# A change to a kernel

A Trainium2 kernel in raw Bass. Each change is traced through the code before it is run; then its result is given, and at the end why.

## The inputs

From the reference program:

~~~python
D_MODEL = 1024
BATCH = 1
SEQ = 256
DEPTH = 2
NORM_EPS = 1e-6
CONV_WIDTH = 4
DN_HEADS = 4
DN_HEAD_DIM = 128
DN_WIDTH = DN_HEADS * DN_HEAD_DIM
DN_CHUNK = 64
MB_HEADS = 4
MB_HEAD_DIM = 128
MB_WIDTH = MB_HEADS * MB_HEAD_DIM
MB_BLOCK = 256
MB_TOP_K = 3
MB_QUERY_BLOCK = 16
MB_SCALE = MB_HEAD_DIM ** -0.5
ROPE_THETA = 500000.0
ROPE_DIMS = MB_HEAD_DIM // 4
LRU_WIDTH = 512
LRU_GROUPS = 8
LRU_GROUP_DIM = LRU_WIDTH // LRU_GROUPS
LRU_C = 8.0
N_BRANCH = 3
FFN_HIDDEN = -(-8 * D_MODEL // (3 * 256)) * 256
IN_SPLIT_WIDTHS = (DN_WIDTH, DN_WIDTH, DN_WIDTH, DN_WIDTH, DN_HEADS, DN_HEADS,
                   MB_WIDTH, MB_WIDTH, MB_WIDTH, LRU_WIDTH, LRU_WIDTH, N_BRANCH * D_MODEL)
IN_COLS = sum(IN_SPLIT_WIDTHS)
kernel_name = 'hybrid_deltanet_moba_rglru_block'
~~~

The reference program's inputs, by name, type and shape:

~~~text
x: float32 [1, 256, 1024]
norm_mix: float32 [2, 1024]
w_in: float32 [2, 1024, 7688]
b_gate: float32 [2, 3072]
dn_conv: float32 [2, 4, 1536]
dn_a_log: float32 [2, 4]
dn_dt_bias: float32 [2, 4]
dn_norm: float32 [2, 128]
dn_out: float32 [2, 512, 1024]
mb_out: float32 [2, 512, 1024]
lru_conv_w: float32 [2, 4, 512]
lru_conv_b: float32 [2, 512]
lru_w_r: float32 [2, 8, 64, 64]
lru_b_r: float32 [2, 512]
lru_w_i: float32 [2, 8, 64, 64]
lru_b_i: float32 [2, 512]
lru_lambda: float32 [2, 512]
lru_out: float32 [2, 512, 1024]
w_o: float32 [2, 1024, 1024]
norm_ffn: float32 [2, 1024]
ffn_in: float32 [2, 1024, 5632]
ffn_down: float32 [2, 2816, 1024]
norm_final: float32 [1024]
~~~

## The kernel

This version passes the check below. Parts that the changes do not touch are left out, as marked.

~~~python
from contextlib import ExitStack
import numpy as np
import concourse.bass as bass
from concourse import mybir
F32 = mybir.dt.float32
F32R = mybir.dt.float32r
I32 = mybir.dt.int32
ALU = mybir.AluOpType
ACT = mybir.ActivationFunctionType
AX = mybir.AxisListType.X
P = 128
D = 1024
T = 256
L = 2
# ... lines 15 to 43 left out
    at = 0
# ... lines 45 to 57 left out
class Signal:
    def __init__(self, sem, name, known):
        self.sem, self.name = sem, name
        self.marks = known.get(name, {})
        self.n, self.new, self.layer = 0, {}, -1
    def up(self, step=None, layer=None):
        self.n += 1
        if step is not None:
            self.mark(step, layer)
        return self.sem, 1
    def mark(self, step, layer=None):
        self.new[self.layer if layer is None else layer, step] = self.n
    def at(self, layer, step):
# ... lines 71 to 77 stand in the diff
            return ctx.enter_context(nc.sbuf_tensor(name, shape, dt))
        def sem(name):
            return ctx.enter_context(nc.semaphore(name))
        raw = sb("raw", [P, RING, HALF])
        whi = sb("whi", [P, RING, HALF], F32R)
        wlo = sb("wlo", [P, RING, HALF], F32R)
        x = sb("x", [P, 2, D])
        ahi = sb("ahi", [P, KT, T], F32R)
        alo = sb("alo", [P, KT, T], F32R)
        proj = sb("proj", [P, NT, T])
        bhi = sb("bhi", [P, 12, T], F32R)
        blo = sb("blo", [P, 12, T], F32R)
        con = sb("con", [P, NCON])
        ident = sb("ident", [P, P])
# ... lines 92 to 98 left out
        inv = sb("inv", [P, 8, P])
        attnT = sb("attnT", [P, 8, P])
        Vb = sb("Vb", [P, 8, HD])
        Kend = sb("Kend", [P, HEADS, HD])
        small = sb("small", [P, 308])
        wab = sb("wab", [P, KT, 16], F32R)
        rab = sb("rab", [P, L, KT, 8])
        bank = [ctx.enter_context(nc.psum_tensor(f"bank{i}", [P, 512], F32)) for i in range(8)]
        loaded_raw = [sem(f"loaded_raw{i}") for i in range(RING)]
        loaded_x = [sem(f"loaded_x{i}") for i in range(2)]
        loaded_final, loaded_ident = sem("loaded_final"), sem("loaded_ident")
        loaded_gb = [sem(f"loaded_gb{i}") for i in range(2)]
# ... lines 111 to 116 stand in the diff
        PO = Signal(sem("gpsimd_done"), "po", known)
        signals = (PE, DV, AC, PO)
        block = ctx.enter_context(nc.Block())
        def c_(name, n=None, p=slice(0, P)):
            return con[p, CON[name]:CON[name] + n]
        def p_(name, i=0, n=1, p=slice(0, P)):
            return par[p, OFF[name] + i:OFF[name] + i + n]
        sm = {}
        at = 0
        for name, n in [("gcol", 8), ("bcol", 8), ("egc", 8), ("gneg", 8), ("mx", 8), ("rs", 8),
                        ("brh", 4), ("bih", 4), ("sp2", 4), ("sp4n", 4), ("nwh", 1), ("anex", 4), ("hr", 2), ("s2r", 2),
                        ("s4", 4), ("wn", 2), ("un", 2), ("v", 12), ("vabs", 12), ("e", 12), ("s", 12), ("s2", 12), ("acc", 12),
# ... lines 129 to 133 left out
        def tiles(t, n, p=slice(0, P)):
            return proj[p, t:t + n, :]
        def flat(ap):
            return ap.rearrange("p a b -> p (a b)")
        def mat(t):
            return flat(tiles(t, 2)).rearrange("p (g c) -> p g c", g=8)
        def wide(t, n):
            return flat(tiles(t, n)).rearrange("p (g c) -> p g c", c=P)
        def over(ap, n):
            return ap.unsqueeze(1).broadcast_to([ap.shape[0], n, ap.shape[1]])
        def each(ap, n):
            return ap.unsqueeze(2).broadcast_to([ap.shape[0], ap.shape[1], n])
# ... lines 146 to 152 stand in the diff
        lower, upper = slice(0, 64), slice(64, 128)
        halves = ((0, lower), (1, upper))
        other = (upper, lower)
        quads = (slice(0, 4), slice(4, 8))
        def b3(i, g):
            return bank[i][:, :].rearrange("p (g c) -> p g c", g=g)
        def ffn_half(f):
            if f < 4:
                return "gu", 0, f
            j, r = divmod(f - 4, 6)
            if j == PAIRS - 1:
                return "dn", j, r
# ... lines 165 to 211 left out
        def _(sp):
            def load(m):
                if m >= RING:
                    sp.wait_ge(*DV.at("w", ("lo", m - RING)))
                sp.dma_start(raw_of(m), wstream[m // 2, :, (m % 2) * HALF:(m % 2 + 1) * HALF]).then_inc(loaded_raw[m % RING], 16)
            sp.dma_start(x[:, 0, :], x_in[:, 0, :]).then_inc(loaded_x[0], 16)
            sp.dma_start(ident[:, :], ident_in).then_inc(loaded_ident, 16)
            sp.dma_start(nrm[:, :], norms).then_inc(loaded_nrm, 16)
            load(0)
            sp.dma_start(x[:, 1, :], x_in[:, 1, :]).then_inc(loaded_x[1], 16)
            for m in range(1, 4):
                load(m)
            sp.dma_start(rab[:, :, :, :], ab_in).then_inc(loaded_ab, 16)
            sp.dma_start(con[:, :], consts).then_inc(loaded_con, 16)
            load(4)
            for l in range(L):
                if l:
                    sp.wait_ge(*DV.at(l - 1, ("mixed", 3)))
                sp.dma_start(par[:, :], params[l]).then_inc(loaded_par, 16)
                for k in range(NH):
                    j, r = divmod(k - 2 * FFN0 - 6, 6)
                    if r == 0 and by_transfer(j):
                        for t in range(2):
                            sp.wait_ge(*DV.at(l, ("hid32", j, t)))
                            for a in range(4):
                                sp.dma_start(turned[j % 2, :, :, t * P + 32 * a:t * P + 32 * a + 32].rearrange("b c r -> c b r"),
                                             proj[32 * a:32 * a + 32, TH + 2 * (j % 2) + t, :].rearrange("c (b r) -> c b r", r=32)).then_inc(written_hid, 16)
                    if r == 1 and by_transfer(j):
# ... lines 240 to 245 stand in the diff
                        if k == (GATE0 + 5, GATE0 + 2)[e] if e < 2 else k == GATE0 + 4 * e + 1:
                            sp.wait_ge(*(DV.at(l, ("gate", e - 2, 1)) if e > 1 else PE.at(l, "o0" if e else ("vn", 1))))
                            sp.dma_start(flat(tiles(GB[e % 2], 2)), gbias[l, e]).then_inc(loaded_gb[e % 2], 16)
                    if l == L - 1 and k == 2 * FFN0:
                        sp.wait_ge(*DV.at(l, ("mixed", 3)))
                        sp.dma_start(flat(tiles(FINAL, 4)), final).then_inc(loaded_final, 16)
            for t, c in ((0, 0), (0, 1), (1, 0), (1, 1)):
                sp.wait_ge(*(DV.at(L, ("out", t)) if c else AC.at(L, ("out", t))))
                sp.dma_start(out[:, t, c * 512:(c + 1) * 512], x[:, t, c * 512:(c + 1) * 512]).then_inc(stored, 16)
            sp.wait_ge(stored, 64)
        @block.tensor
        def _(pe):
# ... lines 258 to 263 left out
            def cols(j):
                return slice(j * P, (j + 1) * P)
# ... lines 266 to 272 left out
            def y_half(l, k, base):
                br, m = (k // 2 - C_IN) % 3, l * NH + k
                for t in range(2):
                    tok = slice(t * P, (t + 1) * P)
                    for i in range(2):
                        kt, col = (k % 2) * 2 + i, slice(i * 512, (i + 1) * 512)
# ... lines 279 to 283 left out
            def by_tokens(l, k, hi, lo, first):
                m = l * NH + k
                for t in range(2):
                    tok = slice(t * P, (t + 1) * P)
                    for c in range(2):
                        dst, col = bank[4 + 2 * t + c][:, :], slice(c * 512, (c + 1) * 512)
# ... lines 290 to 293 left out
            def by_tokens_last(l, k, hi, lo, between):
                for t in range(2):
                    tok = slice(t * P, (t + 1) * P)
                    for h in range(2):
                        m = l * NH + k - 1 + h
                        for c in range(2):
                            dst, col = bank[4 + 2 * t + c][:, :], slice(c * 512, (c + 1) * 512)
# ... lines 301 to 309 left out
            def gate_up_first(l, k, q, between):
                for t in range(2):
                    tok = slice(t * P, (t + 1) * P)
                    for h in range(2):
                        m = l * NH + k - 1 + h
                        for n in range(2):
                            kt, col = 2 * (q - 1 + h) + n, slice(n * 512, (n + 1) * 512)
# ... lines 317 to 331 left out
            def gate_up(l, k, j, q):
                m = l * NH + k
                for t in range(2):
                    tok = slice(t * P, (t + 1) * P)
# ... lines 336 to 338 left out
                    for n in range(2):
                        kt, col = 2 * q + n, slice(n * 512, (n + 1) * 512)
# ... lines 341 to 350 left out
            def turn_hidden(l, j):
                for t in range(2):
                    pe.wait_ge(*DV.at(l, ("hid", j, t)))
                    for f in range(2):
                        ins = pe.transpose(bank[3][:, f * T + t * P:f * T + (t + 1) * P],
                                           proj[:, HID + 2 * (j % 2) + t, f * P:(f + 1) * P], ident[:, :])
                ins.then_inc(*PE.up(("hT", j)))
            def turn_last(l, t):
                pe.wait_ge(*DV.at(l, ("hid", PAIRS - 1, t)))
                for f in range(2):
                    ins = pe.transpose(bank[2 + t][:, f * P:(f + 1) * P],
                                       proj[:, HID + 2 * ((PAIRS - 1) % 2) + t, f * P:(f + 1) * P], ident[:, :])
                ins.then_inc(*PE.up(("hT", PAIRS - 1, t)))
            def down_half(l, k, j, q, t):
                m, b, tok = l * NH + k, 2 * (j % 2) + q, slice(t * P, (t + 1) * P)
                for c in range(2):
                    dst, col = bank[4 + 2 * t + c][:, :], slice(c * 512, (c + 1) * 512)
# ... lines 368 to 407 left out
            def x_transpose(l, step, t):
                for c in range(2):
# ... lines 410 to 415 left out
                    for kt in range(4 * c, 4 * c + 4):
                        col = slice(kt * P, (kt + 1) * P)
                        src = x[:, t, col] if step == "ffn" else flat(tiles(XS + 4 * t, 4))[:, col]
                        ins = pe.transpose(xt_of(kt, t), src, ident[:, :])
                        if kt % 2:
                            ins.then_inc(*PE.up((step, "xT", t, kt // 2)))
            def token_half(l, k, q, t, dst):
                m, tok = l * NH + k, slice(t * P, (t + 1) * P)
                for n in range(2):
                    kt, col = 2 * q + n, slice(n * 512, (n + 1) * 512)
# ... lines 426 to 473 left out
            def turn_mixed(l, hf):
                for t in range(2):
                    pe.wait_ge(*DV.at(l, ("mixf", hf, t)))
                    for f in range(4):
                        ins = pe.transpose(mix_turned(hf, f // 2)[:, (f % 2) * T + t * P:(f % 2) * T + (t + 1) * P],
                                           mix_tiles(t, hf)[:, f * P:(f + 1) * P], ident[:, :])
# ... lines 480 to 482 left out
            def turn(b, j, src):
                return pe.transpose(b3(b + j // 4, 4)[:, j % 4, :], src, ident[:, :])
            def side(l, k):
# ... lines 486 to 491 left out
                if k == 4:
                    pe.wait_ge(loaded_con, 16)
                    pe.wait_ge(*DV.at(l, "abrows"))
                    for m in range(2):
                        ins = exact(bank[3][:, T + 8 * m:T + 8 * m + 8], proj[0:16, AB, m * P:(m + 1) * P], c_("fold", 8, slice(0, 16)))
# ... lines 497 to 518 left out
                if k == 15:
                    pe.wait_ge(*AC.at(l, "dif"))
                    for g in range(8):
                        h, m = divmod(g, 2)
                        tok = proj[:, TK + h, m * P:(m + 1) * P]
                        ins = exact(b3(4 + g // 4, 4)[:, g % 4, :], tok, tok)
                    ins.then_inc(*PE.up("kk"))
                if k == 21:
                    pe.wait_ge(*AC.at(l, "kend"))
                    for g in range(8):
                        h, m = divmod(g, 2)
                        tok = slice(m * P, (m + 1) * P)
                        ins = exact(b3(6 + g // 4, 4)[:, g % 4, :], proj[:, TK + h, tok], proj[:, TQ + h, tok])
# ... lines 532 to 539 left out
                if 19 <= k <= 28:
                    i, part = divmod(k - 19, 2)
                    if part == 0:
                        pe.wait_ge(*DV.at(l, ("level", i)))
                        for g in range(4):
                            for a, pa in halves:
                                exact(b3(4, 8)[pa, g, :], mat(CM)[pa, g, :], Tm[pa, g, :])
                            for a, pa in halves:
                                ins = exact(b3(5, 8)[other[a], 4 + g, :], mat(CM)[pa, 4 + g, :], Tm[pa, 4 + g, :])
                        ins.then_inc(*PE.up(("X", i)))
                    else:
                        pe.wait_ge(*AC.at(l, ("xcopy", i)))
                        for g in range(4):
                            for a, pa in halves:
                                exact(b3(4, 8)[pa, g, :], mat(XM)[pa, g, :], Rm[pa, g, :])
                            for a, pa in halves:
                                ins = exact(b3(5, 8)[pa, 4 + g, :], mat(XM)[other[a], 4 + g, :], Rs[other[a], g, :])
                        ins.then_inc(*PE.up(("RX", i)))
                if k == 29:
                    pe.wait_ge(*DV.at(l, "blocks"))
                    for g in range(8):
                        ins = exact(b3(4, 8)[upper, g, :], mat(N01)[lower, g, :], Tm[lower, g, :])
                    ins.then_inc(*PE.up("XN"))
                if k == 30:
                    pe.wait_ge(*AC.at(l, "xn"))
                    for g in range(8):
                        ins = exact(b3(5, 8)[lower, g, :], mat(XM)[upper, g, :], inv[upper, g, SUB:P])
                    ins.then_inc(*PE.up("corner"))
                if k == 31:
                    pe.wait_ge(*DV.at(l, "rope"))
                    pe.wait_ge(*AC.at(l, "vb"))
                    pe.wait_ge(*AC.at(l, ("mv", 1)))
                    for h in range(HEADS):
# ... lines 573 to 588 stand in the diff
                        exact(d0, vt[:, h, :], pt[:, h, :])
                        exact(d1, vt[:, h, :], pt[:, 4 + 2 * h, :], True, False)
                        ins = exact(d1, vt[:, 4 + h, :], pt[:, 5 + 2 * h, :], False, True)
                    ins.then_inc(*PE.up("pv"))
                if k == 31:
                    pe.wait_ge(*DV.at(l, "inverse"))
                    for h in range(HEADS):
                        ins = exact(b3(7, 4)[:, h, :], inv[:, 2 * h, :], Vb[:, 2 * h, :])
                    ins.then_inc(*PE.up(("vn", 0)))
                if k == 32:
                    pe.wait_ge(*AC.at(l, ("vn", 0)))
                    for h in range(HEADS):
                        ins = exact(b3(5, 4)[:, h, :], Kend[:, h, :], wide(VN0, 2)[:, h, :])
                    ins.then_inc(*PE.up("state"))
                    for h in range(HEADS):
                        ins = exact(b3(4, 4)[:, h, :], attnT[:, 2 * h, :], wide(VN0, 2)[:, h, :])
                    ins.then_inc(*PE.up("o0"))
                if k == 34:
                    pe.wait_ge(*AC.at(l, "state"))
                    pe.wait_ge(*DV.at(l, "masked"))
                    for h in range(HEADS):
                        ins = exact(b3(7, 4)[:, h, :], proj[:, TK + h, P:T], wide(S1, 2)[:, h, :])
                    ins.then_inc(*PE.up("ks"))
                    for h in range(HEADS):
                        ins = exact(b3(6, 4)[:, h, :], proj[:, TQ + h, P:T], wide(S1, 2)[:, h, :])
                    ins.then_inc(*PE.up("qs"))
                if k == 36:
                    pe.wait_ge(*DV.at(l, "w"))
                    for h in range(HEADS):
                        ins = exact(b3(7, 4)[:, h, :], inv[:, 2 * h + 1, :], wide(WB, 2)[:, h, :])
                    ins.then_inc(*PE.up(("vn", 1)))
                if k == 37:
                    pe.wait_ge(*AC.at(l, ("vn", 1)))
# ... lines 622 to 634 stand in the diff
                if k == 42:
                    pe.wait_ge(*DV.at(l, "gated"))
                    for h in range(HEADS):
                        for m in range(2):
                            ins = turn(4, 2 * h + m, wide(OZ, 4)[:, 4 * m + h, :])
                    ins.then_inc(*PE.up("oT"))
            pe.wait_ge(*DV.at(0, "zeros"))
            for i in range(6):
                exact(bank[7][:, :], tmp[:, 0, 0:P], tmp[:, 0, :])
            pe.wait_ge(loaded_ident, 16)
            for l in range(L):
                PE.layer = l
                if l == 0:
                    x_transpose(l, "mix", 0)
                for k in range(NH):
# ... lines 650 to 673 left out
                    elif c < C_IN + C_Y:
                        i = c - C_IN
                        if half == 0:
# ... lines 677 to 681 left out
                            if i == 2:
                                pe.wait_ge(*DV.at(l, "lru_out"))
# ... lines 684 to 701 left out
                    else:
                        f = k - 2 * FFN0
                        kind, j, q = ffn_half(f)
                        if kind == "gu" and j == 0:
                            if q % 2:
                                gate_up_first(l, k, q, lambda: x_transpose(l, "ffn", 1))
                        elif kind == "gu":
# ... lines 709 to 718 left out
        def _(act):
            def hi(m):
# ... lines 721 to 723 left out
                act.copy(whi_of(m), raw_of(m)).then_inc(*AC.up(("hi", m), "w"))
# ... lines 725 to 727 left out
            def x_round(l, step, nidx, t, kts):
                tok = slice(t * P, (t + 1) * P)
# ... lines 730 to 769 left out
            def wab_hi(l):
                if l == 0:
                    act.wait_ge(loaded_ab, 16)
                act.copy(wab[:, :, 0:8], rab[:, l, :, :]).then_inc(*AC.up("wabh"))
# ... lines 774 to 794 left out
            def side(l, k):
# ... lines 796 to 808 left out
                if k == 12:
                    act.wait_ge(*PE.at(l, "gbc"))
                    for g in range(8):
                        act.activation(wide(E1, 4)[:, g, :], b3(4 + g // 4, 4)[:, g % 4, :], ACT.Identity, bias=sm["gneg"][:, g:g + 1]).then_inc(*AC.up("dif"))
                    act.activation(sm["egc"], sm["gcol"], ACT.Exp).then_inc(*AC.up())
                if k == 13:
                    act.wait_ge(*PO.at(l, "causal"))
                    act.activation(wide(E1, 4), wide(E1, 4), ACT.Exp).then_inc(*AC.up("decays"))
                if k in (13, 21):
                    name, b, turned = ("ssk", 6, "kT") if k == 13 else ("ssq", 2, "qT")
                    act.wait_ge(*PE.at(l, turned))
                    for g in range(8):
                        act.activation(wide(SQJ, 4)[:, g, :], b3(b + g // 4, 4)[:, g % 4, :], ACT.Square,
                                       accum_out=sm[name][:, g:g + 1]).then_inc(*AC.up())
                    AC.mark(name)
                if k == 16:
                    act.wait_ge(*DV.at(l, "decay"))
                    for h in range(HEADS):
                        act.activation(Kend[:, h, :], b3(6 + h // 2, 4)[:, 2 * h % 4, :], ACT.Copy, scale=wide(E1, 4)[:, 2 * h, P - 1:P]).then_inc(*AC.up("kend"))
                if 20 <= k <= 29 and k % 2 == 0:
                    act.wait_ge(*DV.at(l, ("level", (k - 20) // 2)))
                    for a, pa in halves:
                        act.copy(Rs[other[a], :, :], Rm[pa, 4:8, :]).then_inc(*AC.up())
                    act.wait_ge(*PE.at(l, ("X", (k - 20) // 2)))
                    for b, gs in enumerate(quads):
                        act.copy(mat(XM)[:, gs, :], b3(4 + b, 8)[:, gs, :]).then_inc(*AC.up(("xcopy", (k - 20) // 2)))
                if k == 30:
                    act.wait_ge(*PE.at(l, "XN"))
                    act.copy(mat(XM)[upper, :, :], b3(4, 8)[upper, :, :]).then_inc(*AC.up("xn"))
                if k == 33:
                    act.wait_ge(*PE.at(l, "state"))
                    act.copy(flat(tiles(S1, 2)), bank[5][:, :]).then_inc(*AC.up("state"))
                if k == 29:
                    act.wait_ge(*PE.at(l, "vT"))
                    act.wait_ge(*DV.at(l, "vsc"))
                    for g in range(8):
                        act.activation(Vb[:, g, :], b3(2 + g // 4, 4)[:, g % 4, :], ACT.Copy, scale=sm["vsc"][:, g:g + 1]).then_inc(*AC.up("vb"))
                if k in (AT[6] + 2, AT[7] + 2, AT[8] + 2, AT[9] + 2, AT[14] + 2, AT[15] + 2):
                    c = CHUNK[k // 2 - 1]
                    act.wait_ge(*PE.at(l, ("bulk", k - 1)))
                    act.copy(flat(tiles(2 * c, 2)), in_bank(c)[:, :]).then_inc(*AC.up(("in", c)))
                if k == MV0 + 4:
                    for t in range(2):
                        act.wait_ge(*PE.at(l, ("mv", t)))
                        act.copy(flat(tiles(VTOK + 2 * t, 2)), bank[6 + t][:, :]).then_inc(*AC.up(("mv", t)))
                if k == 33:
                    act.wait_ge(*DV.at(l, "rowmax"))
                    pr = flat(tiles(PR, 6))
                    for g in range(8):
                        a, b = (g * P, g * P + P) if g < 4 else (512 + (g - 4) * T, 512 + (g - 3) * T)
                        act.activation(pr[:, a:b], pr[:, a:b], ACT.Exp, bias=sm["mx"][:, g:g + 1], scale=HD ** -0.5,
                                       accum_out=sm["rs"][:, g:g + 1]).then_inc(*AC.up())
                    AC.mark("exp")
# ... lines 862 to 872 stand in the diff
                    AC.mark("mbhi")
                if k == 4:
                    for t in range(2):
                        act.wait_ge(*PE.at(l, ("z", t)))
                        act.activation(flat(tiles(ZT + 2 * t, 2)), bank[4 + t][:, :], ACT.Tanh, scale=0.5).then_inc(*AC.up(("tz", t)))
# ... lines 878 to 884 stand in the diff
                        act.activation(proj[:, dst + t, :], bank[2 + t // 2][:, (t % 2) * T:(t % 2 + 1) * T], ACT.Tanh,
                                       bias=sm[bias][:, t:t + 1], scale=0.5).then_inc(*AC.up())
                    AC.mark("tanh_i" if k == 41 else "tanh_r")
                if k == 39:
                    for m in range(2):
                        if m:
                            act.wait_ge(*DV.at(l, "o1"))
                        for h in range(HEADS):
# ... lines 893 to 904 stand in the diff
                                       bias=sm["sp2"][:, t:t + 1], scale=sm["sp2"][:, t:t + 1]).then_inc(*AC.up())
                    AC.mark("a0")
                if k == 43:
# ... lines 908 to 923 stand in the diff
                    e = (k - GATE0 - 5) // 4
                    act.wait_ge(*DV.at(l, ("gate", e, 1)))
                    act.activation(tiles(TG + 4 * e, 4), tiles(TG + 4 * e, 4), ACT.Tanh, scale=0.5).then_inc(*AC.up(("gate", e)))
                if k in (68, 74):
                    hf = (k - 68) // 6
                    act.wait_ge(*PE.at(l, ("mixT", hf)))
                    for i in range(2):
                        q = 2 * hf + i
                        act.activation(flat(ahi[:, 2 * q:2 * q + 2, :]), mix_turned(hf, i)[:, :], ACT.Copy, scale=0.5).then_inc(*AC.up(("mixhi", q)))
                if k == 2 * FFN0:
                    ffn_norm(l)
                for j in range(PAIRS):
# ... lines 936 to 942 left out
                    if k == 2 * FFN0 + ffn_turned(j):
# ... lines 944 to 947 left out
                        act.copy(flat(bhi[:, 2 * (j % 2):2 * (j % 2) + 2, :]), hid_turned(j)).then_inc(*AC.up(("hidhi", j)))
            def last_group(l):
# ... lines 950 to 954 left out
                def hidhi(t):
                    act.wait_ge(*PE.at(l, ("hT", j, t)))
                    act.copy(bhi[:, 2 * (j % 2):2 * (j % 2) + 2, t * P:(t + 1) * P],
# ... lines 958 to 961 left out
                act.copy(flat(bhi[:, 2 * ((j - 1) % 2):2 * ((j - 1) % 2) + 2, :]), hid_turned(j - 1)).then_inc(*AC.up(("hidhi", j - 1)))
# ... lines 963 to 991 left out
        def _(dv):
            def step(ins, name=None):
                ins.then_inc(*DV.up(name))
                return DV.n
            def settle(back=0):
                dv.wait_ge(*DV.last(back))
# ... lines 998 to 1041 left out
            def x_add(l, step_name, k, t, c):
                dv.wait_ge(*PE.at(l - 1 if step_name == "mix" else l, ("acc", k, t, c)))
                cols = slice(c * 512, (c + 1) * 512)
                step(dv.tensor_tensor(x[:, t, cols], bank[4 + 2 * t + c][:, :], x[:, t, cols], ALU.add), (step_name, "x", t, c))
            def x_split(l, name, nidx, t, kts):
                tok = slice(t * P, (t + 1) * P)
# ... lines 1048 to 1106 left out
            def last_update():
# ... lines 1108 to 1114 left out
                step(dv.tensor_scalar(tiles(FINAL, 4), tiles(FINAL, 4), ROOT, None, ALU.mult), "final")
# ... lines 1116 to 1125 left out
            def side(l, k):
# ... lines 1127 to 1174 left out
                if k == 5:
                    for t in range(2):
                        dv.wait_ge(*AC.at(l, ("tz", t)))
                        step(dv.scalar_tensor_tensor(out=flat(tiles(TZ + 2 * t, 2)), in0=flat(tiles(ZT + 2 * t, 2)), scalar=1.0,
                                                     in1=bank[4 + t][:, :], op0=ALU.add, op1=ALU.mult), ("zs", t))
                if k == 15:
# ... lines 1181 to 1188 left out
                    step(dv.tensor_tensor(wide(E1, 4), wide(E1, 4), each(sm["kb"], P), ALU.mult), "decay")
# ... lines 1190 to 1193 left out
                if k == 17:
                    dv.wait_ge(*PE.at(l, "kk"))
                    dv.wait_ge(*DV.at(l, "decay"))
                    for b in range(2):
                        gs = slice(4 * b, 4 * b + 4)
                        for a, pa in halves:
                            cs = slice(SUB * a, SUB * a + SUB)
                            step(dv.tensor_tensor(mat(NC)[pa, gs, :], b3(4 + b, 4)[pa, :, cs], wide(E1, 4)[pa, gs, cs], ALU.mult))
                    for b in range(2):
                        gs = slice(4 * b, 4 * b + 4)
                        step(dv.tensor_tensor(mat(N01)[lower, gs, :], b3(4 + b, 4)[lower, :, SUB:P], wide(E1, 4)[lower, gs, SUB:P], ALU.mult), "n01")
# ... lines 1205 to 1211 left out
                if k == 22:
                    dv.wait_ge(*PE.at(l, "qk"))
                    for b in range(2):
                        gs = slice(4 * b, 4 * b + 4)
                        step(dv.tensor_tensor(attnT[:, gs, :], b3(6 + b, 4), wide(E1, 4)[:, gs, :], ALU.mult), "attn")
                if 20 <= k <= 29:
# ... lines 1218 to 1222 left out
                    elif i < 4:
                        dv.wait_ge(*PE.at(l, ("RX", i)))
                        for b, gs in enumerate(quads):
                            step(dv.tensor_tensor(Rm[:, gs, :], Rm[:, gs, :], b3(4 + b, 8)[:, gs, :], ALU.subtract))
                        settle()
                        step(dv.transpose(flat(Tm[:, :, :]), flat(Rm[:, :, :])), ("level", i + 1))
                    else:
                        dv.wait_ge(*PE.at(l, ("RX", i)))
                        for a, pa in halves:
                            for b, gs in enumerate(quads):
                                step(dv.tensor_tensor(inv[pa, gs, SUB * a:SUB * a + SUB], Rm[pa, gs, :], b3(4 + b, 8)[pa, gs, :], ALU.subtract))
# ... lines 1234 to 1237 left out
                if k == 31:
                    dv.wait_ge(*PE.at(l, "corner"))
                    step(dv.tensor_scalar(inv[lower, :, SUB:P], b3(5, 8)[lower, :, :], -1.0, None, ALU.mult), "inverse")
                if k == 35:
# ... lines 1242 to 1244 left out
                    for h in range(HEADS):
                        step(dv.scalar_tensor_tensor(out=wide(WB, 2)[:, h, :], in0=b3(7, 4)[:, h, :], scalar=sm["n1"][:, h:h + 1],
                                                     in1=Vb[:, 2 * h + 1, :], op0=ALU.mult, op1=ALU.add), "w")
                if k == 38:
                    dv.wait_ge(*PE.at(l, "qs"))
                    for h in range(HEADS):
                        step(dv.tensor_scalar(wide(O1, 2)[:, h, :], b3(6, 4)[:, h, :], sm["egc"][:, 2 * h + 1:2 * h + 2], None, ALU.mult))
                    dv.wait_ge(*PE.at(l, "o1"))
                    settle()
                    step(dv.tensor_tensor(flat(tiles(O1, 2)), flat(tiles(O1, 2)), bank[5][:, :], ALU.add), "o1")
# ... lines 1255 to 1259 left out
                if k == 41:
                    settle()
                    for m in range(2):
                        for h in range(HEADS):
                            step(dv.scalar_tensor_tensor(out=wide(OZ, 4)[:, 4 * m + h, :], in0=wide(O1, 2)[:, h, :] if m else b3(4, 4)[:, h, :],
                                                         scalar=sm["ro"][:, 2 * h + m:2 * h + m + 1], in1=wide(TZ, 4)[:, 4 * m + h, :],
# ... lines 1266 to 1271 left out
                if k in (13, 21):
# ... lines 1273 to 1276 left out
                    r, s = (tiles(t, 4, slice(0, 32)) for t in (TMQ if k == 13 else TMK, ROT))
                    step(dv.stream_shuffle(s, r, [(i + 16) % 32 for i in range(32)]), ("shuffle", k == 21))
                if k in (14, 23):
                    r = tiles(TMQ if k == 14 else TMK, 4, slice(0, 32))
                    dv.wait_ge(*DV.at(l, ("shuffle", k == 23)))
                    step(dv.tensor_tensor(r, r, over(c_("cos", 256, slice(0, 32)), 4), ALU.mult))
                if k in (16, 25):
                    s = tiles(ROT, 4, slice(0, 32))
                    dv.wait_ge(*DV.at(l, ("shuffle", k == 25)))
                    step(dv.tensor_tensor(s, s, over(c_("sin", 256, slice(0, 32)), 4), ALU.mult), ("cossin", k == 25))
                if k in (19, 28):
                    r, s = (tiles(t, 4, slice(0, 32)) for t in (TMQ if k == 19 else TMK, ROT))
                    dv.wait_ge(*DV.at(l, ("cossin", k == 28)))
                    step(dv.tensor_tensor(r, r, s, ALU.add), "rope")
                if k == 32:
                    dv.wait_ge(*PE.at(l, "scores"))
                    pr = flat(tiles(PR, 6))
                    p0 = pr[:, 0:512].rearrange("p (h k) -> p h k", h=4)
                    step(dv.tensor_tensor(p0, b3(6, 4), over(c_("causal", 128), 4), ALU.add))
                    for b in range(2):
                        p1 = pr[:, 512 + 512 * b:1024 + 512 * b].rearrange("p (h k) -> p h k", h=2)
                        s1 = bank[2 + b][:, :].rearrange("p (h k) -> p h k", h=2)
                        step(dv.tensor_copy(p1[:, :, 0:P], s1[:, :, 0:P]))
                        step(dv.tensor_tensor(p1[:, :, P:T], s1[:, :, P:T], over(c_("causal", 128), 2), ALU.add), "masked")
                if k == 33:
                    pr = flat(tiles(PR, 6))
                    p0 = pr[:, 0:512].rearrange("p (h k) -> p h k", h=4)
                    dv.wait_ge(*DV.at(l, "masked"))
                    step(dv.tensor_reduce(sm["mx"][:, 0:4], p0, AX, ALU.max))
                    step(dv.tensor_reduce(sm["mx"][:, 4:8], pr[:, 512:1536].rearrange("p (h k) -> p h k", h=4), AX, ALU.max))
                    settle()
                    step(dv.tensor_scalar(sm["mx"], sm["mx"], -(HD ** -0.5), None, ALU.mult), "rowmax")
                if k == 34:
                    dv.wait_ge(*AC.at(l, "exp"))
                    step(dv.reciprocal(sm["rs"], sm["rs"]))
                    settle()
                    pr = flat(tiles(PR, 6))
                    p0 = pr[:, 0:512].rearrange("p (h k) -> p h k", h=4)
# ... lines 1315 to 1321 stand in the diff
                                              flat(bhi[:, 4 + 2 * i:6 + 2 * i, :]), ALU.subtract), "mb_out")
                if k in (AT[12] + 2, AT[13] + 2):
                    c = CHUNK[k // 2 - 1]
                    dv.wait_ge(*AC.at(l, ("xtap", c - 12)))
                    conv(l, [in_bank(c)[:, i * T:(i + 1) * T] for i in range(2)], [proj[:, XC + 2 * (c - 12) + i, :] for i in range(2)],
                         [OFF["conv"] + TAPS * (2 * c - 12 + i) for i in range(2)], ("xc", c - 12))
                if k == 43:
# ... lines 1329 to 1364 stand in the diff
                if k > GATE0 and (k - GATE0) % 4 == 0 and (k - GATE0) // 4 <= 6:
                    e = (k - GATE0) // 4 - 1
                    dv.wait_ge(loaded_gb[e % 2], 16 * (3 * l + e // 2 + 1))
                    for t in range(2):
                        dv.wait_ge(*PE.at(l, ("gate", e, t)))
                        step(dv.tensor_tensor(gate_tiles(e, t), gate_bank(e, t)[:, :], flat(tiles(GB[e % 2], 2)), ALU.add), ("gate", e, t))
                c = k // 2 - 1 - C_IN
                if k % 2 == 0 and 0 <= c < C_Y:
                    hf, br = divmod(c, 3)
# ... lines 1374 to 1379 stand in the diff
                    if br:
                        for t in range(2):
                            settle(1)
                            step(dv.tensor_tensor(mix_tiles(t, hf), mix_tiles(t, hf), gate_tiles(e, t), ALU.add), ("mixf", hf, t))
                if k in (68, 74):
                    hf = (k - 68) // 6
                    for i in range(2):
                        q = 2 * hf + i
                        dv.wait_ge(*AC.at(l, ("mixhi", q)))
                        step(dv.scalar_tensor_tensor(out=flat(alo[:, 2 * q:2 * q + 2, :]), in0=mix_turned(hf, i)[:, :], scalar=0.5,
                                                     in1=flat(ahi[:, 2 * q:2 * q + 2, :]).bitcast(F32), op0=ALU.mult, op1=ALU.subtract),
                             ("mixed", q))
                if k == 2 * FFN0:
                    ffn_update(l)
                for j in range(PAIRS):
# ... lines 1395 to 1405 left out
                    if k == 2 * FFN0 + ffn_turned(j):
                        b = slice(2 * (j % 2), 2 * (j % 2) + 2)
# ... lines 1408 to 1410 left out
            def last_group(l):
# ... lines 1412 to 1419 left out
                def hidden(t):
                    b, tok = slice(2 * (j % 2), 2 * (j % 2) + 2), slice(t * P, (t + 1) * P)
# ... lines 1422 to 1426 left out
                b = slice(2 * ((j - 1) % 2), 2 * ((j - 1) % 2) + 2)
# ... lines 1428 to 1441 left out
            step(dv.tensor_scalar(mixw, mixw, ROOT, None, ALU.mult), "norms")
# ... lines 1443 to 1460 left out
        def _(po):
            for l in range(L):
                PO.layer = l
                po.wait_ge(*AC.at(l, "dif"))
                po.affine_select(wide(E1, 4), wide(E1, 4), [[0, 8], [1, P]], ALU.is_ge, -1e4, base=0, channel_multiplier=-1).then_inc(*PO.up("causal"))
# ... lines 1466 to 1490 left out
def kernel(x, norm_mix, w_in, b_gate, dn_conv, dn_a_log, dn_dt_bias, dn_norm, dn_out, mb_out,
           lru_conv_w, lru_conv_b, lru_w_r, lru_b_r, lru_w_i, lru_b_i, lru_lambda, lru_out,
# ... lines 1493 to 1495 left out
    A = np.asarray
# ... lines 1497 to 1501 left out
    ys = np.stack([A(dn_out), A(mb_out), A(lru_out)], 1).reshape(L, 3, 4, P, 2, 512)
# ... lines 1503 to 1537 left out
    nm, nf = tiled(norm_mix, KT), tiled(norm_ffn, KT)
    norms = np.concatenate([w[l] for l in range(L) for w in (nm, nf)], 1)
    gbias = np.ascontiguousarray(np.broadcast_to(A(b_gate).reshape(L, 6, 1, 512), (L, 6, P, 512)))
    final = np.broadcast_to(A(norm_final)[None, :], (P, D))
    ab = win[:, :, 2048:2056].reshape(L, KT, P, 8).transpose(2, 0, 1, 3)
    xs = A(x).reshape(2, P, D).transpose(1, 0, 2)
    arrays = {"stream_dram": stream, "params_dram": par, "gbias_dram": gbias, "consts_dram": _constants(),
              "norms_dram": np.ascontiguousarray(norms), "final_dram": np.ascontiguousarray(final),
              "x_dram": np.ascontiguousarray(xs), "ident_dram": np.eye(P, dtype=np.float32),
              "ab_dram": np.ascontiguousarray(ab)}
    known = {}
    for _ in range(3):
# ... lines 1550 to 1555 stand in the diff
    y = np.asarray(r.results[0]["out_dram"])
    return np.ascontiguousarray(y.transpose(1, 0, 2)).reshape(1, T, D)
~~~

## The check

Each version is built for the chip and then run in the instruction-level simulator with its race detector on. The run must end, and the outputs must be finite and agree with the reference within bounds. A version can fail by a data race, a semaphore race, a deadlock, NaN or inf, wrong values, a read of memory that it has not written, or a refusal by the build. The simulator fills memory that was never written with NaN and refuses most reads of bytes that still belong to an earlier tile.

## Change 1, to the kernel above

~~~diff
--- before.py
+++ after.py
@@ -71,7 +71,7 @@
         return self.sem, self.marks.get((layer, step), 1)
     def last(self, back=0):
         return self.sem, self.n - back
-def build(nc, wstream, params, gbias, consts, norms, final, x_in, ident_in, ab_in, turned, out, known):
+def build(nc, wstream, params, gbias, consts, norms, final, x_in, ident_in, ab_in, turned, probs, out, known):
     ctx = ExitStack()
     with ctx:
         def sb(name, shape, dt=F32):
@@ -111,6 +111,7 @@
         loaded_con, loaded_nrm, loaded_par, loaded_ab = (sem(n) for n in ("loaded_con", "loaded_nrm", "loaded_par", "loaded_ab"))
         stored = sem("stored")
         written_hid, loaded_hid = sem("written_hid"), sem("loaded_hid")
+        written_probs, loaded_probs = sem("written_probs"), sem("loaded_probs")
         PE = Signal(sem("tensor_done"), "pe", known)
         DV = Signal(sem("vector_done"), "dv", known)
         AC = Signal(sem("scalar_done"), "ac", known)
@@ -146,7 +147,7 @@
         ROT, AB, E1, NC, N01, CM, XM = 48, 44, 36, 40, 42, 44, 46
         SQJ, XS = 52, 36
         PR, PT, VTOK = 48, 54, 8
-        S1, WB, VN0, VN1, O1, OJ, OZ, ZT = 36, 16, 18, 38, 20, 8, 4, 4
+        S1, WB, VN0, VN1, O1, OJ, OZ, ZT = 36, 16, 18, 38, 20, 24, 4, 4
         XC, TR, TI, A0, UU, HS = 12, 8, 0, 24, 20, 12
         MIX, GB = 0, (16, 18)
         JUNK, FINAL, XW = 44, TZ, 8
@@ -240,6 +241,16 @@
                         sp.wait_ge(written_hid, 128 * hid_count(l, j))
                         sp.dma_start(proj[:, HID + 2 * (j % 2):HID + 2 * (j % 2) + 2, :],
                                      turned[j % 2].rearrange("(f b) c t -> (b c) f t", f=2)).then_inc(loaded_hid, 16)
+                    if k == 38:
+                        sp.wait_ge(*DV.at(l, "probs32"))
+                        for a in range(4):
+                            for b in range(4):
+                                sp.dma_start(probs[b].rearrange("c (g q) -> c g q", q=P)[:, :, 32 * a:32 * a + 32],
+                                             flat(tiles(PT, 6, slice(32 * a, 32 * a + 32))).rearrange("c (g k) -> c g k", k=P)[:, :, 32 * b:32 * b + 32]
+                                             ).then_inc(written_probs, 16)
+                    if k == 40:
+                        sp.wait_ge(written_probs, 256 * (l + 1))
+                        sp.dma_start(flat(tiles(PR, 6)), probs.rearrange("b c n -> (b c) n")).then_inc(loaded_probs, 16)
                     if l * NH + k + RING < NM:
                         load(l * NH + k + RING)
                     for e in range(6):
@@ -573,16 +584,10 @@
                         exact(b3(6, 4)[:, h, :], proj[:, TMQ + h, 0:P], proj[:, TMK + h, 0:P])
                         ins = exact(bank[2 + h // 2][:, (h % 2) * T:(h % 2 + 1) * T], proj[:, TMQ + h, P:T], proj[:, TMK + h, :])
                     ins.then_inc(*PE.up("scores"))
-                if k == 35:
-                    pe.wait_ge(*DV.at(l, "probs"))
-                    pe.wait_ge(*AC.at(l, "state"))
-                    pr = flat(tiles(PR, 6))
-                    for g in range(12):
-                        ins = pe.transpose(b3((2, 3, 5)[g // 4], 4)[:, g % 4, :], pr[:, g * P:(g + 1) * P], ident[:, :])
-                    ins.then_inc(*PE.up("pT"))
-                if k == 37:
-                    pe.wait_ge(*AC.at(l, "pcopy"))
-                    vt, pt = wide(VTOK, 4), wide(PT, 6)
+                if k == 42:
+                    pe.wait_ge(loaded_probs, 16 * (l + 1))
+                    pe.wait_ge(*AC.at(l, "tanh_i"))
+                    vt, pt = wide(VTOK, 4), wide(PR, 6)
                     for h in range(HEADS):
                         d0 = bank[2 + h // 2][:, (h % 2) * T:(h % 2) * T + P]
                         d1 = bank[2 + h // 2][:, (h % 2) * T + P:(h % 2 + 1) * T]
@@ -622,13 +627,13 @@
                     for h in range(HEADS):
                         ins = exact(b3(5, 4)[:, h, :], attnT[:, 2 * h + 1, :], wide(VN1, 2)[:, h, :])
                     ins.then_inc(*PE.up("o1"))
-                if k in (40, 42):
+                if k in (40, 44):
                     w = "wi" if k == 40 else "wr"
                     if k == 40:
                         pe.wait_ge(*DV.at(l, ("xc", 1)))
+                        pe.wait_ge(*DV.at(l, "masked"))
+                    else:
                         pe.wait_ge(*DV.at(l, "mb_out"))
-                    else:
-                        pe.wait_ge(*AC.at(l, "tanh_i"))
                     for t in range(4):
                         ins = exact(bank[2 + t // 2][:, (t % 2) * T:(t % 2 + 1) * T], p_(w, t * P, P), proj[:, XC + t, :])
                     ins.then_inc(*PE.up(w))
@@ -862,11 +867,7 @@
                 if k == 32:
                     act.wait_ge(*PE.at(l, ("vn", 0)))
                     act.copy(flat(tiles(VN0, 2)), bank[7][:, :]).then_inc(*AC.up(("vn", 0)))
-                if k == 36:
-                    act.wait_ge(*PE.at(l, "pT"))
-                    for i in range(3):
-                        act.copy(flat(tiles(PT + 2 * i, 2)), bank[(2, 3, 5)[i]][:, :]).then_inc(*AC.up("pcopy"))
-                if k == 38:
+                if k == 43:
                     act.wait_ge(*PE.at(l, "pv"))
                     for i in range(2):
                         act.copy(flat(bhi[:, 4 + 2 * i:6 + 2 * i, :]), bank[2 + i][:, :]).then_inc(*AC.up())
@@ -878,7 +879,7 @@
                 if k == 37:
                     act.wait_ge(*PE.at(l, ("vn", 1)))
                     act.copy(flat(tiles(VN1, 2)), bank[7][:, :]).then_inc(*AC.up(("vn", 1)))
-                if k in (41, 43):
+                if k in (41, 45):
                     w, dst, bias = ("wi", TI, "bih") if k == 41 else ("wr", TR, "brh")
                     act.wait_ge(*PE.at(l, w))
                     for t in range(4):
@@ -893,12 +894,12 @@
                             act.activation(wide(OJ, 4)[:, 4 * m + h, :], wide(O1, 2)[:, h, :] if m else b3(4, 4)[:, h, :], ACT.Square,
                                            accum_out=sm["sso"][:, 2 * h + m:2 * h + m + 1]).then_inc(*AC.up())
                     AC.mark("osq")
-                if k == 44:
+                if k == 46:
                     act.wait_ge(*AC.last())
                     for t in range(4):
                         act.activation(proj[:, A0 + t, :], proj[:, TR + t, :], ACT.Exp,
                                        bias=sm["sp4n"][:, t:t + 1], scale=sm["sp4n"][:, t:t + 1]).then_inc(*AC.up())
-                if k == 45:
+                if k == 47:
                     act.wait_ge(*AC.last())
                     for t in range(4):
                         act.activation(proj[:, TR + t, :], proj[:, TR + t, :], ACT.Tanh,
@@ -908,16 +909,16 @@
                     act.wait_ge(*PE.at(l, "oT"))
                     for i in range(2):
                         act.activation(flat(bhi[:, 2 * i:2 * i + 2, :]), bank[4 + i][:, :], ACT.Copy, scale=sm["nwh"]).then_inc(*AC.up(("dnhi", i)))
-                if k == 48:
+                if k == 50:
                     act.wait_ge(*DV.at(l, "lru_m"))
                     act.activation(tiles(TR, 4), tiles(TR, 4), ACT.Sqrt).then_inc(*AC.up("sqT"))
-                if k == 51:
+                if k == 53:
                     act.wait_ge(*DV.at(l, "lru_uv"))
                     act.activation(tiles(TI, 4), tiles(TLY, 4), ACT.Square).then_inc(*AC.up("y2"))
-                if k == 53:
+                if k == 55:
                     act.wait_ge(*DV.at(l, "gelu_in"))
                     act.activation(tiles(TI, 4), tiles(TI, 4), ACT.Tanh, scale=float(np.sqrt(2 / np.pi))).then_inc(*AC.up("gelu_t"))
-                if k == 56:
+                if k == 58:
                     act.wait_ge(*DV.at(l, "lru_f"))
                     act.activation(bhi[:, 8:12, :], tiles(TI, 4), ACT.Copy, scale=0.25).then_inc(*AC.up("lruhi"))
                 if k > GATE0 + 4 and (k - GATE0) % 4 == 1 and (k - GATE0 - 5) // 4 < 6:
@@ -1315,7 +1316,10 @@
                     p1 = pr[:, 512:1536].rearrange("p (h k) -> p h k", h=4)
                     step(dv.tensor_tensor(p0, p0, each(sm["rs"][:, 0:4], P), ALU.mult))
                     step(dv.tensor_tensor(p1, p1, each(sm["rs"][:, 4:8], T), ALU.mult), "probs")
-                if k == 39:
+                    settle()
+                    for i in range(3):
+                        step(dv.transpose(flat(tiles(PT + 2 * i, 2)), flat(tiles(PR + 2 * i, 2))), "probs32")
+                if k == 44:
                     dv.wait_ge(*AC.at(l, "mbhi"))
                     for i in range(2):
                         step(dv.tensor_tensor(flat(blo[:, 4 + 2 * i:6 + 2 * i, :]), bank[2 + i][:, :],
@@ -1329,36 +1333,36 @@
                     dv.wait_ge(*AC.at(l, "tanh_i"))
                     step(dv.scalar_tensor_tensor(out=tiles(TI, 4), in0=tiles(TI, 4), scalar=1.0, in1=tiles(XC, 4),
                                                  op0=ALU.add, op1=ALU.mult))
-                if k == 47:
+                if k == 49:
                     dv.wait_ge(*AC.at(l, "a0"))
                     settle()
                     step(dv.scalar_tensor_tensor(out=tiles(HSM, 4), in0=tiles(A0, 4), scalar=1.0,
                                                  in1=tiles(TR, 4), op0=ALU.add, op1=ALU.mult), "lru_m")
                     settle()
                     step(dv.tensor_scalar(tiles(A0, 4), tiles(HSM, 4), -1.0, 1.0, ALU.mult, ALU.add))
-                if k == 49:
+                if k == 51:
                     dv.wait_ge(*AC.at(l, "sqT"))
                     settle()
                     step(dv.scalar_tensor_tensor(out=tiles(HSM, 4), in0=tiles(A0, 4), scalar=1.0, in1=tiles(TR, 4),
                                                  op0=ALU.add, op1=ALU.mult))
                     settle()
                     step(dv.tensor_tensor(tiles(HSM, 4), tiles(HSM, 4), tiles(TI, 4), ALU.mult), "lru_uv")
-                if k == 50:
+                if k == 52:
                     dv.wait_ge(*DV.at(l, "lru_uv"))
                     for t in range(4):
                         step(dv.tensor_tensor_scan(proj[:, HS + t, :], proj[:, A0 + t, :], proj[:, HSM + t, :], 0.0, ALU.mult, ALU.add))
-                if k == 52:
+                if k == 54:
                     dv.wait_ge(*AC.at(l, "y2"))
                     step(dv.tensor_scalar(tiles(TI, 4), tiles(TI, 4), 0.044715, 1.0, ALU.mult, ALU.add))
                     settle()
                     step(dv.tensor_tensor(tiles(TI, 4), tiles(TI, 4), tiles(TLY, 4), ALU.mult), "gelu_in")
-                if k == 54:
+                if k == 56:
                     dv.wait_ge(*AC.at(l, "gelu_t"))
                     step(dv.scalar_tensor_tensor(out=tiles(TI, 4), in0=tiles(TI, 4), scalar=1.0, in1=tiles(TLY, 4),
                                                  op0=ALU.add, op1=ALU.mult))
                     settle()
                     step(dv.tensor_tensor(tiles(TI, 4), tiles(TI, 4), tiles(HS, 4), ALU.mult), "lru_f")
-                if k == 57:
+                if k == 59:
                     dv.wait_ge(*AC.at(l, "lruhi"))
                     step(dv.scalar_tensor_tensor(out=blo[:, 8:12, :], in0=tiles(TI, 4), scalar=0.25, in1=bhi[:, 8:12, :].bitcast(F32),
                                                  op0=ALU.mult, op1=ALU.subtract), "lru_out")
@@ -1374,6 +1378,7 @@
                     e = 2 * br + hf
                     dv.wait_ge(*PE.at(l, ("bulk", k - 1)))
                     dv.wait_ge(*AC.at(l, ("gate", e)))
+                    dv.wait_ge(*DV.at(l, "lru_out"))
                     for t in range(2):
                         step(dv.scalar_tensor_tensor(out=gate_tiles(e, t) if br else mix_tiles(t, hf), in0=gate_tiles(e, t), scalar=1.0,
                                                      in1=bank[y_bank(c) + t][:, :], op0=ALU.add, op1=ALU.mult), ("y", c))
@@ -1550,6 +1555,7 @@
         nc = bacc.Bacc("TRN2", target_bir_lowering=False, num_devices=1)
         args = [nc.dram_tensor(n, a.shape, mybir.dt.from_np(a.dtype), kind="ExternalInput").ap() for n, a in arrays.items()]
         args.append(nc.dram_tensor("turned_dram", (2, 8, 32, T), F32, kind="Internal").ap())
+        args.append(nc.dram_tensor("probs_dram", (4, 32, 12 * P), F32, kind="Internal").ap())
         o = nc.dram_tensor("out_dram", (P, 2, D), F32, kind="ExternalOutput").ap()
         known = build(nc, *args, o, known)
     r = run_bass_kernel_spmd(nc, [arrays], core_ids=[0])
~~~

### Trace

1. Diff in order.
- `build` gains `probs`; new semaphores `written_probs`, `loaded_probs`.
- `OJ` moves from tile 8 to 24.
- SP: k=38 sends 16 DMAs from PT to DRAM; k=40 sends one DMA from DRAM into PR.
- PE: `pT` is removed; `pv` moves from 37 to 42 and reads PR; `wr` moves from 42 to 44; the waits of `wi` and `wr` change.
- ACT: `pcopy` is removed; `mbhi` moves from 38 to 43; `tanh_r` and later LRU steps move two later.
- DVE: three transposes follow `probs`; `mb_out` moves from 39 to 44; LRU steps move two later; the y step waits for `lru_out`.
- Host: `probs_dram` is (4, 32, 1536).

2. Arguments. `args` holds nine inputs, then turned, then probs. `build(nc, *args, o, known)` matches `ab_in, turned, probs, out, known`. This closes.

3. Is the transpose right? The Trainium skill's VectorE page says DVE transposes 32×32 blocks only. After `dv.transpose`, PT[32a+c, g, 32b+r] = PR[32a+r, g, 32b+c]. The DMA for (a, b) writes `probs[b]`[c, g, 32a+r] from that element. For a=0, b=0 it fills queries 0..31 of keys 0..31; for a=1, b=2, queries 32..63 of keys 64..95; for a=b=3, queries and keys 96..127. Reload by `"b c n -> (b c) n"` puts key 32b+c on its partition, so PR[k, g, q] = probability[q, g, k]. `pv` uses g = h, 4+2h, 5+2h as before, within 12 groups. Each of the three transposes is [128, 512], covering all six tiles. Values hold.

4. DMA legality. Both sides are [32, 12, 32], with a contiguous last dim and partitions only in dim 0. Runs are 128 bytes. Dim 32 gives 16 engines, 24 descriptors each plus the completion, far below 65,535.

5. Counts. Sixteen DMAs of 16 give 256 per layer; SP waits for `256 * (l + 1)`: 256, then 512. Could a later increment satisfy the wait early? No: the total needs every issued DMA complete, and layer 1 issues its DMAs after the first wait. `loaded_probs` gives 16, then 32, one DMA per layer.

6. Reads and writes of PR and PT. Both `probs` multiplies precede `settle()`, which waits on the latest DVE count, so the transposes read finished data. `probs32` is marked again on each step and keeps the last count; SP waits for it. PT tiles 54, 55 were touched by ACT through SQJ (52..55) at 21; DVE's wait for `exp` at 33 comes after that on ACT. Reload of PR comes after `written_probs`, hence after the transposes; ACT's Exp precedes `probs`. PE waits for `loaded_probs` before reading. Layer 1's DRAM writes follow layer 0's reload through PE `pv`, ACT `mbhi`, DVE `mb_out`, then layer 1's `probs32`.

7. Banks 2 and 3. `scores` is read by DVE under `masked`; `wi` at PE 40 now waits for `masked`. `tanh_i` at ACT 41 reads `wi`; `pv` at PE 42 waits for `tanh_i`. `mbhi` reads at ACT 43, then DVE 44 waits for `mbhi`, reads, and marks `mb_out`; PE 44 waits for it before `wr`; ACT 45 waits for `wr`. The chain has one owner at each moment. `gate_bank` and its PE waits are left out, so their use of these banks at 44 and 45 is not shown.

8. Waits lost with `pT` and `pcopy`. Bank 5: `state` is copied by ACT at 33 and PE waits for it at 34, so `o1` at 37 writes a free bank. VTOK: PE waited for `("mv", 1)` at 31, so `pv` has its values. ACT's read of bank 4 (`o0`) at 39 formerly also sat behind `pv`; it still follows `("vn", 1)` at ACT 37, which PE issues after `o0`.

9. VTOK (8..11) now lives until 42. OJ leaves 8 for 24..27. TR is also 8..11: its first write, `tanh_r` at ACT 45, waits for `wr`, which PE performs after `pv`. OJ against A0 (24..27): both are written by ACT, and step 46 has `act.wait_ge(*AC.last())`. Does another buffer hold 24..27 at 39? XC is 12 and TLY, WB and O1 do not reach it as far as printed; TZ, HSM and the target of `xtap` are left out. No printed line places data there.

10. Deadlock. SP at 38 waits for DVE 34, with halves through 37+RING already requested; DVE 34 needs ACT 33 and PE 31, both earlier. At 40 SP's new wait is only for DMAs already issued. Later GB transfers wait for `o0` (PE 32) and `("vn", 1)` (PE 36). PE 42 needs SP 40 and ACT 41, which needs PE 40. PE 44 needs DVE 44, which needs ACT 43, which needs `pv` and `oT` from PE 42. Same-k waits of PE on DVE also exist at 31 (`inverse`). The printed edges form no circle.

11. LRU shift. ACT 46, 47 precede DVE 49 (`a0`); DVE 49 precedes ACT 50; 51 precedes 53; 53 precedes 54; 54, 55, 56, 58, 59 follow by named waits. HS overwrites XC (12..15) at 52; `wr` had read XC before `tanh_r`, which precedes `a0`. TI (0..3) is read until `lru_out`, while MIX is 0; the y step writes mix tiles, and `dv.wait_ge(*DV.at(l, "lru_out"))` sits ahead of it. DVE issues `lru_out` at 59. C_IN is left out; if y came before 59, that wait would stop DVE on itself. Mix consumption at 68 with three y chunks per half places the first y evacuation near 62, after 59.

12. Later writers of 48..59: gate tiles start at TG, left out. If they take 48..59, gates 3 to 5 come at least twelve halves after gate 0, whose evacuation is at GATE0+4, and DVE has waited for `mbhi` at 44, after `pv`. SP's reads of PT finished before `loaded_probs`, so that chain covers them too.

13. Forecast: the printed chains stay ordered and the transpose arithmetic is correct. The riskiest new access is the DMA overwriting PR in place; `sp.wait_ge(written_probs, 256 * (l + 1))`, behind `probs32`, closes it. Residual doubt lies in unseen tile assignments around 24 and the unseen gate banks. A pass is expected.

Verdict before the run: it passes the check (chance of passing: 77 in 100).

### Result

The version passed the check.

## Why change 1 passed

A near version failed with a data race:

~~~text
RaceCondition: Single-core race (core 0)
WRITE(proj) without proper synchronization with prior op READ(proj) which is DVE instruction #320, but this WRITE is only synchronized with DVE instructions through #318.
Prior Instruction I-8611 : DVE TensorScalarPtr wait:S[scalar_done]>=228 out=[dt.float32r@blo_set+2048:[[3072, 128], [1, 1024]]] in=[dt.float32@proj_set:[[15360, 128], [1, 1024]], 0.25, dt.float32@bhi_set+2048:[[3072, 128], [1, 1024]]] op0=AluOpType.mult reverse0=False op1=AluOpType.subtract reverse1=False apply_transpose=False is_tensor_scalar_addr=False is_scalar_tensor_tensor=True is_tensor_tensor_scan=False negate_second_output=False  update:S[vector_done]++1
[cut]
~~~

From that version to this one:

~~~diff
--- before.py
+++ after.py
@@ -1379,4 +1379,5 @@
                     dv.wait_ge(*PE.at(l, ("bulk", k - 1)))
                     dv.wait_ge(*AC.at(l, ("gate", e)))
+                    dv.wait_ge(*DV.at(l, "lru_out"))
                     for t in range(2):
                         step(dv.scalar_tensor_tensor(out=gate_tiles(e, t) if br else mix_tiles(t, hf), in0=gate_tiles(e, t), scalar=1.0,
~~~

The place that could most easily have broken is the reuse of `TI` (tiles 0 to 3) as mix storage. `MIX` is 0, and the change moves `lru_out`, the last printed reader of `TI` in the LRU chain, from DVE 57 to DVE 59, two halves closer to the y steps.

The added `dv.wait_ge(*DV.at(l, "lru_out"))` keeps it right: DVE waits for the completion of `lru_out` before a y step writes. Without that line, the y step has only the `("bulk", k - 1)` and `("gate", e)` waits of its own ahead of the write.

The near version differs by that line alone. The prior instruction in its message is the `lru_out` step: factor 0.25, 1024 elements of `proj` from offset 0, output at `blo_set+2048`, which is index 8 of 256-wide rows. It is DVE instruction #320, and the write is ordered only through #318. The message cuts off the writer; it is likely the first y step writing `mix_tiles`.

The deciding rule follows from the message and the one-line repair: program order on DVE does not order this read and write for the detector. The skill page on VectorE measures a same-engine read-after-write hazard, not this order. What protected the earlier kernel, with `lru_out` at 57, is not printed, likely waits on other engines.

On a chip. No chip run of this version is shown, and a pass in the simulator leaves that open.

The trace in hindsight. The forecast was right. Step 11 decided it: it names the write of mix tiles over `TI` and quotes the `lru_out` wait ahead of it. Its doubt that the wait might stop DVE on itself is settled by the pass; "near 62" rested on left-out `C_IN` and remains a guess. Step 13 put the greatest risk at "the DMA overwriting PR in place"; the near run shows a race at the y write once its wait is gone, while no run tests the DMA wait. Recounted: 16 DMAs of 16 give 256, 384 runs over 16 engines give 24, and `OJ` holds 24 to 27. Step 9 counts `TLY` among the buffers that do not reach tiles 24 to 27 "as far as printed", but its tile number is not printed, so that part is unsupported. Step 10 leaves out that the GB transfers for `e > 1` wait for DVE's `("gate", e - 2, 1)`. The other steps hold against the printed code. Steps 7, 9 and 12 leaned on left-out gate banks and tiles; the pass settles those for the checker.

To carry over. When a change delays the last reader of a buffer, find the next writer of those tiles, on the same engine too, and check that a semaphore wait covers that reader's completion.
